# A change to a kernel

A Trainium2 kernel in Tile. Each change is traced through the code before it is run; then its result is given, and at the end why.

## The inputs

From the reference program:

~~~python
D_MODEL = 2048
BATCH = 1
SEQ = 1024
DEPTH = 1
CHUNK = 64
Q_BLOCK = 128
GROUP_W = 512
D_MIX = 4 * GROUP_W
EPS = 1e-6
NEG = -1e30
GMLP_BLOCK = 128
A_GROUPS = 4
A_GDIM = GROUP_W // A_GROUPS
B_HEADS = 8
B_HDIM = GROUP_W // B_HEADS
IDX_HEADS = 8
IDX_DIM = 64
TOPK_MAX = 256
T5_BUCKETS = 32
T5_MAX_DIST = 128
C_HEADS = 4
C_NOPE = 128
C_ROPE = 64
C_VDIM = GROUP_W // C_HEADS
C_QK = C_NOPE + C_ROPE
Q_LORA = 384
KV_LORA = 128
ROPE_BASE = 10000.0
D_HEADS = 8
D_HDIM = GROUP_W // D_HEADS
D_LEFT_CHUNKS = 8
D_BAND = (D_LEFT_CHUNKS + 1) * CHUNK
REL_CLIP = 128
IN_SIZES = (
    GROUP_W, GROUP_W, GROUP_W,
    GROUP_W, B_HDIM, B_HDIM, IDX_HEADS * IDX_DIM, IDX_DIM, IDX_HEADS, GROUP_W,
    Q_LORA, KV_LORA, C_ROPE, GROUP_W,
    GROUP_W, GROUP_W, GROUP_W, GROUP_W,
)
IN_COLS = sum(IN_SIZES)
kernel_name = "chunk_causal_hybrid_head_groups"
_first_inputs = setup_inputs
_narrow_inputs = setup_inputs
~~~

The reference program's inputs, by name, type and shape:

~~~text
x: float32 [1, 1024, 2048]
t5_bias: float32 [32, 8]
norm_g: float32 [1, 2048]
w_in: float32 [1, 2048, 6408]
a_v_gain: float32 [1, 512]
a_ws: float32 [1, 4, 128, 128]
a_bs: float32 [1, 4, 128]
b_q_gain: float32 [1, 64]
b_k_gain: float32 [1, 64]
c_qa_gain: float32 [1, 384]
c_kva_gain: float32 [1, 128]
c_w_qb: float32 [1, 384, 768]
c_w_kvb: float32 [1, 128, 1024]
c_q_gain: float32 [1, 192]
c_k_gain: float32 [1, 192]
d_q_gain: float32 [1, 64]
d_k_gain: float32 [1, 64]
d_rel_bias: float32 [1, 257, 8]
w_out: float32 [1, 2048, 2048]
~~~

## The kernel

This version passes the check below. Parts that the changes do not touch are left out, as marked.

~~~python
import math
from contextlib import ExitStack
import numpy as np
import concourse.bass as bass
import concourse.tile as tile
from concourse import mybir
F32 = mybir.dt.float32
F32R = mybir.dt.float32r
BF16 = mybir.dt.bfloat16
I32 = mybir.dt.int32
AF = mybir.ActivationFunctionType
ALU = mybir.AluOpType
AX = mybir.AxisListType
PSUM = bass.MemoryType.PSUM
P = 128
SEQ = 1024
DM = 2048
KT = DM // P
NB = SEQ // P
# ... lines 20 to 23 left out
A_U, A_V, A_Z = 0, 512, 1024
B_Q, B_K, B_IQ, B_IK, B_Z = 1536, 2048, 2176, 2688, 2760
C_Q, C_KR, C_Z = 3272, 3784, 3848
D_Q, D_K, D_V, D_Z = 4360, 4872, 5384, 5896
GA, GB, GC, GD = 0, 512, 1024, 1536
# ... lines 29 to 48 left out
class Driver:
    def __init__(self):
        self.t = 0.0
        self.threads = []
        self.busy = False
    def spawn(self, gen):
        th = [0.0, gen, None]
        self.threads.append(th)
        return th
# ... lines 58 to 73 left out
    def pump(self):
        if self.busy:
            return
        self.busy = True
        moved = True
        while moved:
            moved = False
            for th in list(self.threads):
                if self.ready(th):
                    if not self.step(th):
                        self.threads.remove(th)
                    moved = True
                    break
        self.busy = False
    def until(self, cond):
        while not cond():
            self.pump()
            if not cond():
                self.t += 0.2
    def window(self, gens, n):
        gens = iter(gens)
        active, more = [], True
        while True:
            while more and len(active) < n:
                g = next(gens, None)
                if g is None:
                    more = False
                else:
                    active.append([self.t, g, None])
            if not active:
                return
            hit = next((th for th in active if self.ready(th)), None)
            if hit is None:
# ... lines 107 to 110 left out
def build(tc, i, out, dbg=None):
    nc = tc.nc
    V, A, T, G, S = nc.vector, nc.scalar, nc.tensor, nc.gpsimd, nc.sync
    ctx = ExitStack()
    pool = lambda name, **kw: tc.tile_pool(name=name, bufs=kw.pop("bufs", 1), **kw)
    hi_prio = tc.high_priority
    drv = Driver()
    done = set()
    x_d, w_in, w_out = i["x"], i["w_in"], i["w_out"]
    dr = {}
# ... lines 121 to 127 stand in the diff
    qd_d = dram("qd_d", [SEQ, 512])
    kd_d = dram("kd_d", [SEQ, 512])
    vd_d = dram("vd_d", [SEQ, 512])
    cl_d = dram("cl_d", [SEQ, 512])
    qk_d = dram("qk_d", [SEQ, 8 * 192])
    vc_d = dram("vc_d", [SEQ, 512])
    av_d = dram("av_d", [SEQ, 512])
    kn_d = dram("kn_d", [SEQ, 64])
    bv_d = dram("bv_d", [SEQ, 64])
    kr_d = dram("kr_d", [SEQ, 64])
    t5_d = dram("t5_d", [8, 384])
    bd_d = dram("bd_d", [8, 384])
    t5_r = dram("t5_r", [8, P, 384])
    bd_r = dram("bd_r", [8, P, 384])
    pt_d = dram("pt_d", [SEQ, DM])
    tp = ctx.enter_context(pool("tp", side="right"))
    cp = ctx.enter_context(pool("cp"))
    sp = ctx.enter_context(pool("sp"))
    wp = ctx.enter_context(pool("wp"))
    pp = ctx.enter_context(pool("pp", space=PSUM))
    pa = ctx.enter_context(pool("pa", space=PSUM))
# ... lines 149 to 151 left out
    def abank(lat):
        while freed[0] > drv.t:
            yield freed[0] - drv.t
        freed.append(drv.t + lat)
        del freed[0]
        return bank()
    def obank():
        return pa.tile([P, 512], F32, tag="po", name="po", bufs=1)
# ... lines 160 to 162 left out
    def tok(ap, c0, n, m=None):
        v = ap.rearrange("(b p) c -> p b c", p=P)[:, :, c0:c0 + n]
        return v if m is None else v[:, 2 * m:2 * m + 2, :]
    def mm(o, l, r, start, stop):
        n = r.free_size()
        drv.t += n * 1.67e-3 if r.dtype == F32 else max(0.107, n * (0.42e-3 if n >= 256 else 1.67e-3))
        T.matmul(o, l, r, start=start, stop=stop, skip_group_check=True)
# ... lines 170 to 172 left out
    def rsqrt(dst, a, t, V=nc.vector):
# ... lines 174 to 184 left out
        V = eng or nc.vector
# ... lines 186 to 194 left out
        V.tensor_reduce(ss, sq, axis=AX.X, op=ALU.add)
        r = rms_scale(ss, m, d)
        V.tensor_tensor(dst, src, r.unsqueeze(2).to_broadcast([P, m, d]), op=ALU.mult)
        V.tensor_tensor(dst, dst, gain[:, None, :].to_broadcast([P, m, d]), op=ALU.mult)
    def split(hi, lo, src):
        A.copy(hi, src)
        V.tensor_tensor(lo, src, hi.bitcast(F32), op=ALU.subtract)
# ... lines 202 to 206 left out
    def split_half(hi, lo, ps, a=0):
# ... lines 208 to 214 left out
        for src, cname, dst, rows, at, o in jobs:
# ... lines 216 to 220 left out
        for src, cname, dst, rows, at, o in jobs:
# ... lines 222 to 228 left out
    def big(tag, name):
        return tp.tile([P, 4, 512], F32R, tag=tag, name=name, bufs=8)
    xh = [[big("th", "xh") for _ in range(2)] for _ in range(4)]
    xl = [[big("tl", "xl") for _ in range(2)] for _ in range(4)]
# ... lines 233 to 236 left out
    with pool("pr") as pr:
# ... lines 238 to 241 left out
        def load_sw(k):
            tag, n, ty = (("wr", 2, F32), ("wh", 3, F32R), ("wl", 3, F32R))[k // 2 % 3]
            raw = wp.tile([P, 2, 256], ty, tag=tag, name="sw", bufs=n).bitcast(F32)
            rows = w_in[k * P:(k + 2) * P]
# ... lines 246 to 248 left out
        def split_sw(k, raw):
            hi = swh[:, k:k + 2, 0:256]
# ... lines 251 to 253 left out
        def small(b, k0=0, k1=KT):
            if k0 == 0:
                banks[b] = pp.tile([P, 512], F32, tag="pp", name="pp", bufs=4)
            po = banks[b]
# ... lines 258 to 264 left out
        def load(b):
            xt = pr.tile([P, KT, P], F32, tag="xt", name="xt", bufs=3)
            for q in range(4):
                S.dma_start(xt[:, 4 * q:4 * q + 4],
                            x_d[b * P:(b + 1) * P, q * 512:(q + 1) * 512].rearrange("p (k c) -> p k c", k=4))
            return [xt[:, 4 * q:4 * q + 4] for q in range(4)]
# ... lines 271 to 277 left out
        def scale(x4, ss, s1, eng=G):
# ... lines 279 to 284 left out
        def flip(b, x4):
            for q in range(4):
# ... lines 287 to 289 left out
                bs = slice((b % 4) * P, (b % 4 + 1) * P)
                split(xh[q][b // 4][:, :, bs], xl[q][b // 4][:, :, bs], ps.rearrange("p (j c) -> p j c", j=4))
        xs = [load(0)]
        S.dma_start(gb, row_bc(i["norm_g"], DM).rearrange("p (k c) -> p k c", k=KT))
        xs.append(load(1))
        S.dma_start(iwr, w_in[:, B_IK + 64:B_IK + 72].rearrange("(k p) c -> p k c", p=P))
        raws = [load_sw(k) for k in range(0, 8, 2)]
        xs.append(load(2))
        raws += [load_sw(k) for k in range(8, KT, 2)]
# ... lines 299 to 301 left out
        scale(*n0, V)
        n1 = sums(xs[1])
        split(swh[:, :, 256:264], swl[:, :, 256:264], iwr)
        jobs = {0: [], 1: [(0, 0, 8), (1, 0, 8)], 2: [(0, 8, KT), (1, 8, KT)]}
        for b in range(NB):
            flip(b, xs[b])
            if b + 3 < NB:
                xs.append(load(b + 3))
            if b == 0:
                scale(*n1, V)
                for k in range(0, 8, 2):
                    split_sw(k, raws[k // 2])
            if b == 1:
                for k in range(8, KT, 2):
                    split_sw(k, raws[k // 2])
            if b + 2 < NB:
                scale(*sums(xs[b + 2]))
            for j in jobs.get(b, [(b - 1, 0, KT)]):
                small(*j)
        guard.__exit__(None, None, None)
        job = bias_tables(pr.tile([P, KT, P], F32, tag="xt", name="xt", bufs=3).rearrange("p k c -> p (k c)"))
        next(job)
# ... lines 324 to 330 stand in the diff
        G.memset(m, 0.0)
        G.memset(m[rows, c0:c0 + 64], NEG)
        return m
    def gain_tile(pl, src, d, name, scale=None, off=0):
        t = pl.tile([P, d], F32, name=name)
        S.dma_start(t, row_bc(src, d, off))
        if scale is not None:
            V.tensor_scalar(t, t, scale, None, op0=ALU.mult)
# ... lines 339 to 342 left out
    def load_w(k, c0):
        early = c0 == B_IQ and k < 4
        with (ExitStack() if early else hi_prio()):
            raw = wp.tile([P, 2, 256], F32, tag="wr", name="wr", bufs=2)
            S.dma_start(raw, w_in[k * P:(k + 2) * P, c0:c0 + 256].rearrange("(k p) c -> p k c", p=P))
            hi = wp.tile([P, 2, 256], F32R, tag="wh", name="wh", bufs=3)
            lo = wp.tile([P, 2, 256], F32R, tag="wl", name="wl", bufs=3)
            A.copy(hi, raw)
            G.tensor_tensor(lo, raw, hi.bitcast(F32), op=ALU.subtract)
        return hi, lo
    def banks4():
        return [pp.tile([P, 512], F32, tag="pp", name="pp", bufs=4) for _ in range(4)]
    def project(c0, evac):
        pss = banks4()
        for k in range(0, KT, 2):
            wh, wl = load_w(k, c0)
            turns = [(kq, b) for kq in range(2) for b in range(NB)]
            if k in (0, KT - 2):
                turns.sort(key=lambda v: (v[1] // 2, v[0], v[1]))
            for kq, b in turns:
                kk = k + kq
                o = pss[b // 2][:, (b % 2) * 256:(b % 2) * 256 + 256]
                h, l = xtok(xh, kk, b), xtok(xl, kk, b)
                mm(o, h, wh[:, kq], kk == 0 and b % 2 == 0, False)
                mm(o, h, wl[:, kq], False, False)
                mm(o, l, wh[:, kq], False, kk == KT - 1 and b % 2 == 1)
                if b % 2:
                    drv.pump()
        for m in range(4):
            evac(m, pss[m].rearrange("p (b c) -> p b c", b=2))
    def project_t(c0, evac, before=None):
        pss = banks4()
        for k in range(0, KT, 2):
            wh, wl = load_w(k, c0)
            turns = [(kq, j, hf) for kq in range(2) for j in range(2) for hf in range(2)]
            if k in (0, KT - 2):
                turns.sort(key=lambda v: (v[1], v[2], v[0]))
            for kq, j, hf in turns:
                kk = k + kq
                o = pss[2 * j + hf]
                cs = slice(j * P, (j + 1) * P)
                h, l = xh[kk // 4][hf][:, kk % 4], xl[kk // 4][hf][:, kk % 4]
                mm(o, wh[:, kq, cs], h, kk == 0, False)
                mm(o, wh[:, kq, cs], l, False, False)
                mm(o, wl[:, kq, cs], h, False, kk == KT - 1)
                drv.pump()
        if before is not None:
            before()
        for j in range(2):
            for hf in range(2):
                evac(j, hf, pss[2 * j + hf])
    def htile():
        return hp.tile([P, 512], F32, tag="hs", name="hs", bufs=5)
    def ttile():
        return hp.tile([P, 512], F32, tag="ht", name="ht", bufs=1)
    pair = lambda t: t.rearrange("p (b c) -> p b c", b=2)
    def stage(m, ps):
        h = pair(htile())
# ... lines 401 to 416 stand in the diff
                h = stage(m, ps)
                if gain is not None:
                    q = pair(ttile())
                    f = lambda t: t.rearrange("p b (h d) -> p (b h) d", d=64)
                    norm_heads(f(h), f(h), f(q), 8, 64, gain)
                S.dma_start(tok(dst, 256 * c, 256, m), h)
            project(c0 + 256 * c, evac)
    def duo(pl, src, c0, n, bufs=1):
        t = pl.tile([P, NB, P], F32, tag="duo", name="duo", bufs=bufs)[:, :, 0:n]
        S.dma_start(t, tok(src, c0, n))
        return t
    def turn(t, f, lat=2.6):
        for hf in range(2):
            ps = yield from abank(lat)
            for j in range(4):
                v = t[:, 4 * hf + j]
                tr(ps[:v.shape[-1], j * P:(j + 1) * P], v)
            f(slice(512 * hf, 512 * hf + 512), ps)
    def softmax(sS, s_lo, pieces, score, add):
        mx = sp.tile([P, 4], F32, tag="mx", name="mx", bufs=6)
        nm = sp.tile([P, 2], F32, tag="nm", name="nm", bufs=6)
        for n, (s0, w) in enumerate(pieces):
            ps = yield from abank(1.4 + 1.1e-3 * w)
            score(ps[:, :w], s0, w)
            V.tensor_tensor_reduce(sS[:, s0 - s_lo:s0 - s_lo + w], ps[:, :w], add(s0, w), 1.0, LOW,
# ... lines 442 to 445 left out
        A.activation(sS[:, :tot], sS[:, :tot], AF.Exp, bias=nm[:, 0:1], accum_out=den[:, 0:1])
        V.reciprocal(den[:, 1:2], den[:, 0:1])
        G.tensor_scalar(sS[:, :tot], sS[:, :tot], den[:, 1:2], 0.5, op0=ALU.mult, op1=ALU.mult)
    def cut(w):
        return [w] if w <= 512 else [(w // 2 + 127) // P * P, w - (w // 2 + 127) // P * P]
    def runs(s0, end, near):
        out_ = []
        if end - near > s0:
            for w in cut(end - near - s0):
                out_.append((s0, w))
# ... lines 456 to 460 left out
        g = pl.tile([P, 256], F32, tag="gs", name="gs", bufs=2)
# ... lines 462 to 468 left out
    def flow(pl, idx, groups, vs, state, fresh):
        yield lambda: state["turned"] == idx
        n, pend = 0, []
        while n < len(groups) or pend:
            if n < len(groups) and state["pend"] < 2:
                part = list(groups[n:n + 2])
                if len(part) == 2 and (part[0][1][1] is None or part[1][1][0] is None):
                    part.reverse()
                ps = yield from abank(2.6)
                ph = pl.tile([P, 512], F32R, tag="ph", name="ph", bufs=2)
                plo = pl.tile([P, 512], F32R, tag="pl", name="pl", bufs=2)
                full = []
                for a, (s, ins, c0) in enumerate(part):
                    for slot, src in enumerate(ins):
                        c = 256 * a + P * slot
                        if src is None:
                            for t in (ph, plo):
                                G.memset(t[:, c:c + P].bitcast(F32), 0.0)
                        else:
                            tr(ps[:, c:c + P], src)
                            full.append(c)
                cs = slice(full[0], full[-1] + P)
                split(ph[:, cs], plo[:, cs], ps[:, cs])
                state["pend"] += 1
                last = max(drv.t + 2.2, pend[-1][0] + 0.9 if pend else 0.0)
                pend.append((last, part, ph, plo))
                n += 2
                if n >= len(groups):
# ... lines 497 to 502 left out
            at, part, ph, plo = pend.pop(0)
            if fresh:
                at = max(at, state["free"])
            if at > drv.t:
                yield at - drv.t
            if fresh:
                state["po"], state["first"], fresh = obank(), True, False
            for a, (s, ins, c0) in enumerate(part):
                o = state["po"][:, c0:c0 + 256]
                mm(o, vs[:, s], ph[:, 256 * a:256 * a + 256], state["first"], False)
# ... lines 513 to 522 stand in the diff
    score = ip.tile([P, SOFF[NB]], F32, name="score")
    ik = ikpool.__enter__()
    ikh = ik.tile([P, SEQ], F32R, name="ikh")
    ikl = ik.tile([P, SEQ], F32R, name="ikl")
    with pool("ik") as kp:
        V.tensor_scalar(iw, so[:, :, 256:264], float(8 ** -0.5) * 0.125, None, op0=ALU.mult)
        for _ in turn(so[:, :, 128:192], lambda s, ps: split_half(ikh[:, s], ikl[:, s], ps)):
            pass
# ... lines 531 to 533 left out
        kq = kp.tile([P, NB, 64], F32, name="kq")
        norm_heads(kn, so[:, :, 0:64], kq, NB, 64, bk_gain)
# ... lines 536 to 539 left out
    for src, dst in ((t5_d, t5_r), (bd_d, bd_r)):
        S.dma_start(dst, bass.AP(src.tensor, src.offset, [[384, 8], [0, P], [1, 384]]))
    iqp = iqpool.__enter__()
    iq_tiles = {}
    def project_iq():
        for c in range(2):
            def evac(j, hf, ps):
                if j == hf == 0:
                    drv.until(lambda: c == 0 or "idx0" in done)
                    for hh in range(4):
                        iq_tiles[4 * c + hh] = iqp.tile([P, SEQ], F32R, tag="iqs", name="iqs", bufs=4)
                s = slice(512 * hf, 512 * hf + 512)
                a, b_ = iq_tiles[4 * c + 2 * j], iq_tiles[4 * c + 2 * j + 1]
                with hi_prio():
                    split(a[0:64, s], a[64:128, s], ps[0:64])
                    split(b_[64:128, s], b_[0:64, s], ps[64:128])
            project_t(B_IQ + 256 * c, evac)
            done.add(("iq", c))
    def index_thread():
        for c in range(2):
            yield lambda: ("iq", c) in done
            yield 3.0
            for b in range(2, NB):
                for hh in range(4):
                    hd = 4 * c + hh
                    s0 = 0
# ... lines 566 to 579 left out
    def topk(ip, maskb):
# ... lines 581 to 585 left out
        R = ip.tile([P, nq], I32, name="R")
        cand = ip.tile([P, nq], I32, name="cand")
        need = ip.tile([P, nq], F32, name="need")
        t1 = ip.tile([P, SEQ], BF16, name="t1")
# ... lines 590 to 592 left out
        def count(b, th, op, other=False):
# ... lines 594 to 603 left out
        V.tensor_scalar(mi, cnt, TOPK, None, op0=ALU.is_lt)
# ... lines 605 to 615 left out
        for b in range(2, NB):
            n = P * (b + 1)
            th = R.bitcast(F32)[:, b - 2:b - 1]
# ... lines 619 to 621 left out
            V.tensor_scalar(e1[:, :n], sc, th, None, op0=ALU.is_equal)
            V.tensor_tensor_scan(cum[:, :n], e1[:, :n], e1[:, :n], 0.0, op0=ALU.add, op1=ALU.max)
            V.scalar_tensor_tensor(e1[:, :n], cum[:, :n], need[:, b - 2:b - 1], e1[:, :n], op0=ALU.is_le, op1=ALU.mult)
            V.tensor_tensor(t1[:, :n], t1[:, :n], e1[:, :n], op=ALU.add)
            V.tensor_scalar(maskb[:, SOFF[b]:SOFF[b] + n], t1[:, :n], -NEG, NEG, op0=ALU.mult, op1=ALU.add)
            yield 5.0
    def b_attention(ap, maskb):
        kkh = ap.tile([P, SEQ], F32R, name="kkh")
        kkl = ap.tile([P, SEQ], F32R, name="kkl")
# ... lines 631 to 635 left out
        state = {"n": 0, "scored": 0, "turned": 0, "pend": 0, "free": 0.0}
        def unit(idx, hp_, b):
            yield lambda: hp_ in heads and state["scored"] == idx and state["turned"] >= idx - 1
            gs, qs = heads[hp_]
# ... lines 640 to 642 left out
            for a in range(2):
                sS.append(ap.tile([P, SEQ], F32, tag="sS", name="sS", bufs=4))
                if b >= 2:
                    gm = ap.tile([P, 256], F32, tag="gm", name="gm", bufs=2)
                    G.tensor_tensor(gm, gs[a], maskb[:, SOFF[b + 1] - 256:SOFF[b + 1]], op=ALU.add)
                else:
                    gm = gs[a]
                def score_(ps, s0, w):
                    q = qs[a][:, b * P:(b + 1) * P]
                    mm(ps, q, kkh[:, s0:s0 + w], True, False)
                    mm(ps, q, kkl[:, s0:s0 + w], False, True)
                def add_(s0, w):
                    return gm[:, 256 - w:] if s0 + w == W else maskb[:, SOFF[b] + s0:SOFF[b] + s0 + w]
                yield from softmax(sS[a], 0, runs(0, W, near), score_, add_)
            state["scored"] += 1
            yield 3.3 + 3.4 * W / 1024
            groups = [(s, [t[:, s * P:(s + 1) * P] for t in sS], 256 * (b % 2)) for s in range(b + 1)]
            yield from flow(ap, idx, groups, vs, state, b % 2 == 0)
# ... lines 661 to 667 stand in the diff
                f = lambda v, a: v.rearrange("p (b h c) -> p b h c", b=2, h=2)[:, :, a]
                with hi_prio():
                    A.copy(t, po[64:128])
# ... lines 671 to 677 stand in the diff
        def setup(hp_):
            nat = duo(ap, qb_d, P * hp_, P)
            gs = [skew(ap, t5_r, 2 * hp_ + a) for a in range(2)]
            yield 3.5 if hp_ else 10.0
            yield lambda: state["scored"] >= 8 * hp_
            qs = [ap.tile([P, SEQ], F32R, tag="qs", name="qs", bufs=2) for _ in range(2)]
            yield from turn(nat, lambda s, ps: stack2(qs[0][:, s], qs[1][:, s], ps), 4.0)
            yield 2.0
            heads[hp_] = (gs, qs)
# ... lines 687 to 692 left out
        yield from drv.window(units, 4)
    def d_attention(ap):
        state = {"n": 0, "scored": 0, "turned": 0, "pend": 0, "free": 0.0}
        cm = edge_mask(ap, 384, slice(64, 128), 0)
        heads, vals = {}, {}
        def unit(idx, h, m):
# ... lines 699 to 702 left out
            for b in blocks:
                t = ap.tile([P, 640], F32, tag="sS", name="sS", bufs=4)
                lo, end = P * max(0, b - 4), P * (b + 1)
                near = min(end, 256)
                def score_(ps, s0, w):
                    q = qs[:, b * P:(b + 1) * P]
                    mm(ps, q, kh[:, s0:s0 + w], True, False)
                    mm(ps, q, kl[:, s0:s0 + w], False, True)
                def add_(s0, w):
                    if s0 + w == end:
                        return g[:, 256 - w:]
                    return cm[:, 0:w] if b >= 4 else cm[:, 64:64 + w]
                yield from softmax(t, lo, runs(lo, end, near), score_, add_)
                sS.append(t)
                lows.append(lo // P)
            state["scored"] += 1
            yield 4.8
            groups = []
            for s in range(lows[0], blocks[1] + 1):
                ins = [t[:, (s - lo) * P:(s - lo + 1) * P] if lo <= s <= b else None
                       for t, lo, b in zip(sS, lows, blocks)]
                groups.append((s, ins, 256 * (m % 2)))
            yield lambda: h in vals
            yield from flow(ap, idx, groups, vals[h], state, m % 2 == 0)
            if m % 2:
# ... lines 728 to 742 stand in the diff
            nat = duo(ap, kd_d, P * hp_, P)
            yield 3.5
            yield lambda: state["scored"] >= 8 * hp_
            gs = [skew(ap, bd_r, 2 * hp_ + a) for a in range(2)]
            kh = [ap.tile([P, SEQ], F32R, tag="kh", name="kh", bufs=2) for _ in range(2)]
            kl = [ap.tile([P, SEQ], F32R, tag="kl", name="kl", bufs=2) for _ in range(2)]
            def halves(s, ps):
                for a in range(2):
# ... lines 751 to 756 left out
            qs = [ap.tile([P, SEQ], F32R, tag="qs", name="qs", bufs=2) for _ in range(2)]
# ... lines 758 to 760 left out
            for a in range(2):
                heads[2 * hp_ + a] = (gs[a], kh[a], kl[a], qs[a])
# ... lines 763 to 771 left out
        yield from drv.window(units, 4)
    def lora():
        with pool("lw") as lp, ExitStack() as lctx:
# ... lines 775 to 787 left out
            with pool("lr") as lr:
                for k in range(4):
                    raw = lr.tile([P, 1024], F32, tag="lraw", name="lraw", bufs=2)
# ... lines 791 to 801 left out
            def pre(b):
                yield lambda: len(got) + 2 > b
                rows = slice(b * P, (b + 1) * P)
# ... lines 805 to 823 left out
            def main(b):
# ... lines 825 to 827 left out
                rows = slice(b * P, (b + 1) * P)
                ch, cl = ready[b]
                qk = lp.tile([P, 8, 192], F32, tag="qk", name="qk", bufs=2)
                S.dma_start(qk[:, 4, 128:192], kr_d[rows])
                vs = lp.tile([P, 4, P], F32, tag="vs", name="vs", bufs=1)
                for n in range(2):
                    ps = yield from abank(6.0)
                    cs = slice(384 * n, 384 * n + 384)
# ... lines 836 to 840 left out
                for n in range(2):
                    ps = yield from abank(5.0)
                    cs = slice(512 * n, 512 * n + 512)
# ... lines 844 to 866 left out
                t1, t2, t3 = (f[:, 256 * n:256 * n + 256].rearrange("p (h d) -> p h d", d=32) for n in range(3))
                t4 = lp.tile([P, 256], F32, tag="t4", name="t4", bufs=1).rearrange("p (h d) -> p h d", d=32)
# ... lines 869 to 879 left out
    def c_attention(ap):
        state = {"n": 0, "scored": 0, "turned": 0, "pend": 0, "free": 0.0}
# ... lines 882 to 888 left out
        def unit(idx, h, b):
# ... lines 890 to 893 left out
            def score_(ps, s0, w):
# ... lines 895 to 899 left out
                mm(ps, qrs[:, qsl], krl[:, ksl], False, True)
            def add_(s0, w):
                return cm[:, 576 - w:576] if s0 + w == W else cm[:, 0:w]
# ... lines 903 to 907 left out
            while t0 <= b or pend:
                if t0 <= b and state["pend"] < 2:
# ... lines 910 to 914 left out
                    A.copy(pT[:, :tn * P], ps[:, :tn * P])
                    state["pend"] += 1
                    pend.append((drv.t + 1.4, t0, tn, pT))
# ... lines 918 to 925 left out
                at, t1, tn, pT = pend.pop(0)
                if fresh:
                    at = max(at, state["free"])
                if at > drv.t:
                    yield at - drv.t
                if fresh:
                    state["po"], state["first"], fresh = obank(), True, False
                for j in range(tn):
                    mm(state["po"][:, (b % 4) * P:(b % 4 + 1) * P], v[:, t1 + j], pT[:, j * P:(j + 1) * P],
                       state["first"], False)
                    state["first"] = False
                state["pend"] -= 1
# ... lines 938 to 946 stand in the diff
        def setup(h):
            t = nat(192 * h)
            yield 3.5 if h else 13.0
            yield lambda: state["scored"] >= 8 * h
            qnh, qnl, qrs = big1("qnh"), big1("qnl"), big1("qrs")
            yield from turn(t[:, :, 0:128], lambda s, ps: split(qnh[:, s], qnl[:, s], ps))
            yield from turn(t[:, :, 128:192], lambda s, ps: stack(qrs[:, s], ps))
            t = nat(768 + 192 * h)
# ... lines 955 to 958 left out
            yield from turn(t[:, :, 0:128], lambda s, ps: split(knh[:, s], knl[:, s], ps))
# ... lines 960 to 970 left out
        yield from drv.window(units, 4)
    def a_mix(ap):
# ... lines 973 to 980 left out
        ps = yield from abank(1.6)
        for g in range(4):
            tr(ps[:, g * P:(g + 1) * P], ws[:, g])
        A.copy(wT, ps.rearrange("p (g i) -> p g i", g=4))
        G.memset(wT[64:128, :, 0:64], 0.0)
        grp = ug_d.rearrange("(g p) t -> p g t", p=P)
        def unit(b):
            rows = slice(b * P, (b + 1) * P)
# ... lines 989 to 999 left out
            for g in range(4):
                mm(ps[:, g * P:(g + 1) * P], vt[:, g * P:(g + 1) * P], wT[:, g], g == 0, g == 3)
# ... lines 1002 to 1004 left out
            S.dma_start(grp[:, :, rows], f(t))
        yield from drv.window([unit(b) for b in range(NB)], 3)
    def mixers():
# ... lines 1008 to 1010 left out
        mpool = pool("mk", side="right")
# ... lines 1012 to 1015 left out
        yield lambda: "bq" in done
# ... lines 1017 to 1019 left out
        done.add("yb")
        yield lambda: "cq" in done
        yield from lora()
        yield lambda: "dz" in done
        yield 14.0
        with pool("da") as ap:
            yield from d_attention(ap)
        done.add("yd")
        yield lambda: "cz" in done
        with pool("ca") as ap:
            yield from c_attention(ap)
        done.add("yc")
        yield lambda: "au" in done
        with pool("aa") as ap:
# ... lines 1034 to 1055 stand in the diff
        project(C_Q + 256 * c, evac)
# ... lines 1057 to 1111 stand in the diff
                    split_y(kt, S2, a11)
                    split_y(kt, S1, a22)
# ... lines 1114 to 1130 stand in the diff
        S.dma_start(t, w_out[r0:r0 + 256, c0:c0 + 512].rearrange("(k p) c -> p k c", p=P))
        return t[:, :, 0:256], t[:, :, 256:512]
    def split_w(src):
        hi = wp.tile([P, 2, 256], F32R, tag="wh", name="wh", bufs=3)
        lo = wp.tile([P, 2, 256], F32R, tag="wl", name="wl", bufs=3)
        A.copy(hi, src)
        G.tensor_tensor(lo, src, hi.bitcast(F32), op=ALU.subtract)
        return hi, lo
    def product(pss, at, ws, start):
        for h in range(2):
            wh, wl = ws[h]
            turns = [(kq, j) for kq in range(2) for j in range(4)]
# ... lines 1143 to 1149 stand in the diff
                mm(o, yl, wh[:, kq], False, False)
    def rows_of(t, jp):
        return slice(512 * t + 256 * jp, 512 * t + 256 * jp + 256)
    def out_unit(g1, g2, c0, src, dst, rp, last):
        cs = slice(c0, c0 + 512)
        ks1 = [load_wo(g1, h, c0) for h in range(2)]
        ks2 = [load_wo(g2, h, c0) for h in range(2)]
        res = {}
        for jp in range(2):
            for t in range(2):
                res[t, jp] = rp.tile([P, 2, 512], F32, tag="xr", name="xr", bufs=4)
                S.dma_start(res[t, jp], src[rows_of(t, jp), cs].rearrange("(j p) c -> p j c", p=P))
        ws = {}
        with hi_prio():
            ws["b11"] = [split_w(b11) for b11, _ in ks1]
            t2 = []
            for (b11, b12), (_, b22) in zip(ks1, ks2):
                t2.append(op.tile([P, 2, 256], F32, tag="t2", name="t2", bufs=2))
                V.tensor_tensor(b11, b12, b11, op=ALU.subtract)
                V.tensor_tensor(t2[-1], b22, b11, op=ALU.subtract)
            ws["t2"] = [split_w(t) for t in t2]
            ws["t1"] = [split_w(b11) for b11, _ in ks1]
            ws["b21"] = [split_w(b21) for b21, _ in ks2]
            for (_, b12), (_, b22) in zip(ks1, ks2):
                V.tensor_tensor(b12, b22, b12, op=ALU.subtract)
            ws["t3"] = [split_w(b12) for _, b12 in ks1]
            for (b21, _), t in zip(ks2, t2):
                V.tensor_tensor(b21, b21, t, op=ALU.subtract)
            ws["t4"] = [split_w(b21) for b21, _ in ks2]
            ws["b22"] = [split_w(b22) for _, b22 in ks2]
# ... lines 1180 to 1182 left out
        def add(t, n, pss):
            for jp in range(2):
                o = res[t, jp][:, :, 256 * n:256 * n + 256]
                V.tensor_tensor(o, o, f(pss[jp]), op=ALU.add)
        product(X, A11, ws["b11"], True)
        for jp in range(2):
            p1 = rp.tile([P, 512], F32, tag="p1", name="p1", bufs=2)
            A.copy(p1, X[jp])
            for t, n in ((0, 1), (1, 1), (1, 0)):
                o = res[t, jp][:, :, 256 * n:256 * n + 256]
                V.tensor_tensor(o, o, f(p1), op=ALU.add)
        product(Y, S2, ws["t2"], True)
        add(0, 1, Y)
        product(Z, S1, ws["t1"], True)
        add(1, 1, Z)
        product(X, A12, ws["b21"], False)
        add(0, 0, X)
        product(Y, S3, ws["t3"], False)
        add(1, 1, Y)
        add(1, 0, Y)
        product(W, A22, ws["t4"], True)
        add(1, 0, W)
        product(Z, S4, ws["b22"], False)
        def store(t, jp, n0, n1):
            cs = slice(c0 + 256 * n0, c0 + 256 * n1)
            S.dma_start(dst[rows_of(t, jp), cs].rearrange("(j p) c -> p j c", p=P),
                        res[t, jp][:, :, 256 * n0:256 * n1])
        for jp in range(2):
            store(1, jp, 0, 2)
        if last:
            for jp in range(2):
                store(0, jp, 0, 1)
        add(0, 1, Z)
        for jp in range(2):
# ... lines 1217 to 1225 stand in the diff
            out_unit(g1, g2, 512 * c, x_d if n == 0 else pt_d, pt_d if n == 0 else out, rp, n == 1 and c == 3)
    if dbg is not None:
        for k, v in dbg.items():
            S.dma_start(v, dr[k])
    ctx.close()
_SHAPES = {
    "x": (1024, 2048), "t5_bias": (32, 8), "norm_g": (1, 2048), "w_in": (2048, 6408), "a_v_gain": (1, 512),
    "a_ws": (4, 128, 128), "a_bs": (4, 128), "b_q_gain": (1, 64), "b_k_gain": (1, 64), "c_qa_gain": (1, 384),
# ... lines 1234 to 1240 left out
def kernel(**inputs):
# ... lines 1242 to 1246 left out
    given.update(shape_constants())
# ... lines 1248 to 1250 left out
    out = nc.dram_tensor("out_0", (SEQ, DM), F32, kind="ExternalOutput").ap()
    trace(nc, aps, out)
    r = run_bass_kernel_spmd(nc, [arrays], core_ids=[0])
    return r.results[0]["out_0"].reshape(1, SEQ, DM)
~~~

## The check

Each version is built for the chip and then run in the instruction-level simulator with its race detector on. The run must end, and the outputs must be finite and agree with the reference within bounds. A version can fail by a data race, a semaphore race, a deadlock, NaN or inf, wrong values, a read of memory that it has not written, or a refusal by the build. The simulator fills memory that was never written with NaN and refuses most reads of bytes that still belong to an earlier tile. Tile gives a tile its slot at its first write; tiles of one tag take their slots in the order in which the code first writes them, while other ready work may be reordered; a deadlock over slots is found when the kernel is built.

## Change 1, to the kernel above

~~~diff
--- before.py
+++ after.py
@@ -121,7 +121,8 @@
     def dram(name, shape):
         dr[name] = tc.dram_tile(shape, F32, name=name)
         return dr[name]
-    sz_d = dram("sz_d", [2048, SEQ])
+    xs_d = dram("xs_d", [2, 7, 512, 512])
+    ct_d = dram("ct_d", [2560, SEQ])
     y_d = dram("y_d", [2048, SEQ])
     ug_d = dram("ug_d", [512, SEQ])
     qb_d = dram("qb_d", [SEQ, 512])
@@ -324,7 +325,7 @@
         next(job)
         small(NB - 1)
     cp = ctx.enter_context(pool("cq"))
-    hctx, yctx = ExitStack(), ExitStack()
+    hctx = ExitStack()
     hp = hctx.enter_context(pool("hp"))
     def edge_mask(pl, n, rows, c0):
         m = pl.tile([P, n], F32, name="em")
@@ -401,16 +402,6 @@
         with hi_prio():
             A.copy(h, ps)
         return h
-    def project_gate(c0, g0):
-        for c in range(2):
-            def evac(j, hf, ps):
-                h = htile()
-                with hi_prio():
-                    A.activation(h, ps, AF.Tanh, scale=0.5)
-                    V.scalar_tensor_tensor(h, h, 1.0, ps, op0=ALU.add, op1=ALU.mult)
-                r0 = g0 + 256 * c + P * j
-                S.dma_start(sz_d[r0:r0 + P, 512 * hf:512 * hf + 512], h)
-            project_t(c0 + 256 * c, evac)
     def project_heads(c0, dst, gain):
         for c in range(2):
             def evac(m, ps):
@@ -513,10 +504,6 @@
                 state["first"] = False
                 mm(o, vs[:, s], plo[:, 256 * a:256 * a + 256], False, False)
             state["pend"] -= 1
-    def gate(pl, row, c0, n):
-        z = pl.tile([P, n], F32, tag="z", name="z", bufs=1)
-        S.dma_start(z, sz_d[row:row + P, c0:c0 + n])
-        return z
     SOFF = {b: sum(P * (c + 1) for c in range(2, b)) for b in range(2, NB + 1)}
     ipool, ikpool, iqpool = pool("ip"), pool("ikk"), pool("iq")
     ip = ipool.__enter__()
@@ -661,7 +648,6 @@
             if b % 2:
                 po = state["po"]
                 row = GB + P * hp_
-                z = gate(ap, row, P * (b - 1), 256)
                 t = ap.tile([P, 512], F32, tag="yt", name="yt", bufs=1)[0:64]
                 y = ap.tile([P, 256], F32, tag="y", name="y", bufs=1)
                 state["free"] = drv.t + 2.8
@@ -671,7 +657,6 @@
                     for a in range(2):
                         V.tensor_tensor(y[64 * a:64 * a + 64].rearrange("p (b c) -> p b c", b=2),
                                         f(po[0:64], a), f(t, a), op=ALU.add)
-                V.tensor_tensor(y, y, z, op=ALU.mult)
                 S.dma_start(y_d[row:row + P, P * (b - 1):P * (b + 1)], y)
             state["n"] += 1
         heads = {}
@@ -728,15 +713,12 @@
                 po = state["po"]
                 r0, c0 = 64 * (h % 2), 512 * (m // 2)
                 row = GD + 64 * h
-                z = ap.tile([P, 512], F32, tag="z", name="z", bufs=1)
-                S.dma_start(z[r0:r0 + 64], sz_d[row:row + 64, c0:c0 + 512])
                 t = ap.tile([P, 512], F32, tag="yt", name="yt", bufs=1)[0:64]
                 y = ap.tile([P, 512], F32, tag="y", name="y", bufs=1)
                 state["free"] = drv.t + 2.8
                 with hi_prio():
                     A.copy(t, po[64:128])
                     V.tensor_tensor(y[r0:r0 + 64], po[0:64], t, op=ALU.add)
-                V.tensor_tensor(y[r0:r0 + 64], y[r0:r0 + 64], z[r0:r0 + 64], op=ALU.mult)
                 S.dma_start(y_d[row:row + 64, c0:c0 + 512], y[r0:r0 + 64])
             state["n"] += 1
         def setup(hp_):
@@ -938,9 +920,9 @@
             if b % 4 == 3:
                 state["free"] = drv.t + 1.6
                 row, c0 = GC + P * h, P * (b - 3)
-                z = gate(ap, row, c0, 512)
                 y = ap.tile([P, 512], F32, tag="y", name="y", bufs=1)
-                V.tensor_tensor(y, state["po"], z, op=ALU.mult)
+                with hi_prio():
+                    A.copy(y, state["po"])
                 S.dma_start(y_d[row:row + P, c0:c0 + 512], y)
             state["n"] += 1
         heads = {}
@@ -1034,22 +1016,58 @@
             yield from a_mix(ap)
         done.add("am")
     drv.spawn(mixers())
-    def gelu2(ps, r):
-        t, h = r(ttile()), r(htile())
-        with hi_prio():
-            A.copy(h, ps)
+    def gelu2(ps, r, h=None):
+        t = r(ttile())
+        if h is None:
+            h = r(htile())
+            with hi_prio():
+                A.copy(h, ps)
         A.activation(t, h, AF.Square)
         V.tensor_scalar(t, t, 0.044715, 1.0, op0=ALU.mult, op1=ALU.add)
         V.tensor_tensor(t, t, h, op=ALU.mult)
         A.activation(t, t, AF.Tanh, scale=math.sqrt(2.0 / math.pi))
         V.scalar_tensor_tensor(h, t, 1.0, h, op0=ALU.add, op1=ALU.mult)
         return h
+    PRODUCTS = A11, S2, S1, A12, S3, A22, S4 = range(7)
+    def store_x():
+        yield 30.0
+        for chunk in range(2):
+            for kt in range(4):
+                def put(at, t):
+                    S.dma_start(xs_d[chunk, at, P * kt:P * kt + P], t)
+                def block(k, hf):
+                    t = htile()
+                    h, l = (v[2 * chunk + k][hf][:, kt].bitcast(F32) for v in (xh, xl))
+                    G.tensor_tensor(t, h, l, op=ALU.add)
+                    return t
+                a11, a21 = block(0, 0), block(0, 1)
+                yield 5.0
+                put(A11, a11)
+                t = htile()
+                G.tensor_tensor(t, a11, a21, op=ALU.subtract)
+                put(S3, t)
+                yield 5.0
+                a22 = block(1, 1)
+                put(A22, a22)
+                G.tensor_tensor(a21, a21, a22, op=ALU.add)
+                put(S1, a21)
+                yield 5.0
+                t = htile()
+                G.tensor_tensor(t, a21, a11, op=ALU.subtract)
+                put(S2, t)
+                a12 = block(1, 0)
+                put(A12, a12)
+                yield 5.0
+                a21 = htile()
+                G.tensor_tensor(a21, a12, t, op=ALU.subtract)
+                put(S4, a21)
+                yield 5.0
+        done.add("xt")
+    drv.spawn(store_x())
     project_iq()
     project_heads(B_Q, qb_d, bq_gain)
-    project_gate(B_Z, GB)
     done.add("bq")
     project_heads(D_V, vd_d, None)
-    project_gate(D_Z, GD)
     for c in range(2):
         def evac(m, ps):
             S.dma_start(tok(cl_d, 256 * c, 256, m), stage(m, ps))
@@ -1057,55 +1075,25 @@
     done.add("cq")
     project_heads(D_K, kd_d, dk_gain)
     project_heads(D_Q, qd_d, dq_gain)
-    done.add("dz")
-    project_gate(C_Z, GC)
-    done.add("cz")
+    done.update(("dz", "cz"))
+    drv.until(lambda: "xt" in done)
     for c in range(2):
         def evac(m, ps):
             S.dma_start(tok(av_d, 256 * c, 256, m), gelu2(ps, pair))
         project(A_V + 256 * c, evac)
-    for c in range(2):
-        def evac(j, hf, ps):
-            r0 = 256 * c + P * j
-            S.dma_start(ug_d[r0:r0 + P, 512 * hf:512 * hf + 512], gelu2(ps, lambda t: t))
-        project_t(A_U + 256 * c, evac)
-    done.add("au")
-    yp = None
-    for c in range(2):
-        def evac(j, hf, ps):
-            r0, cs = 256 * c + P * j, slice(512 * hf, 512 * hf + 512)
-            t = yp.tile([P, 512], F32, tag="ug", name="ug", bufs=4)
-            S.dma_start(t, ug_d[r0:r0 + P, cs])
-            h = htile()
-            with hi_prio():
-                A.activation(h, ps, AF.Tanh, scale=0.5)
-                V.scalar_tensor_tensor(h, h, 1.0, ps, op0=ALU.add, op1=ALU.mult)
-                V.tensor_tensor(h, h, t, op=ALU.mult)
-            S.dma_start(y_d[GA + r0:GA + r0 + P, cs], h)
-        def before():
-            nonlocal yp
-            if yp is None:
-                drv.until(lambda: "am" in done and not drv.threads)
-                yp = yctx.enter_context(pool("yp"))
-        project_t(A_Z + 256 * c, evac, before)
-    A11, S2, S1, A12, S3, A22, S4 = (0, 0), (0, 1), (0, 2), (0, 3), (1, 0), (1, 1), (1, 2)
-    op = ctx.enter_context(pool("op", side="right"))
     slots = {}
     def split_y(kt, at, src):
-        hi, lo = (t[:, at[1]] for t in slots[kt][at[0]])
-        split(hi, lo, src)
-    def load_y(g, kt):
-        t = op.tile([P, SEQ], F32, tag="ys", name="ys", bufs=3)
-        S.dma_start(t, y_d[512 * g + P * kt:512 * g + P * (kt + 1)])
-        return t
-    def prepare(g1, g2, part):
-        for kt in range(4):
-            slots.setdefault(kt, {})[part] = (big("th", "yh"), big("tl", "yl"))
+        split(*(t[:, kt] for t in slots[at]), src)
+    def renew(ats):
+        for at in ats:
+            slots[at] = (big("th", "yh"), big("tl", "yl"))
+    def prepare(load, part):
+        renew((S3, A22, S4) if part else (A11, S2, S1, A12))
         with hi_prio():
             if part == 0:
                 for kt in range(4):
-                    q, r = load_y(g1, kt), load_y(g2, kt)
-                    a11, a21, a12, a22 = q[:, 0:512], q[:, 512:1024], r[:, 0:512], r[:, 512:1024]
+                    a11, a21 = load(0, kt)
+                    a12, a22 = load(1, kt)
                     split_y(kt, A11, a11)
                     V.tensor_tensor(a22, a21, a22, op=ALU.add)
                     V.tensor_tensor(a11, a22, a11, op=ALU.subtract)
@@ -1114,17 +1102,138 @@
                     split_y(kt, A12, a12)
                 return
             for kt in range(4):
-                q = load_y(g1, kt)
-                V.tensor_tensor(q[:, 0:512], q[:, 0:512], q[:, 512:1024], op=ALU.subtract)
-                split_y(kt, S3, q[:, 0:512])
+                a11, a21 = load(0, kt)
+                V.tensor_tensor(a11, a11, a21, op=ALU.subtract)
+                split_y(kt, S3, a11)
             for kt in range(4):
-                r = load_y(g2, kt)
-                a12, a22 = r[:, 0:512], r[:, 512:1024]
+                a12, a22 = load(1, kt)
                 split_y(kt, A22, a22)
                 V.tensor_tensor(a12, a12, a22, op=ALU.subtract)
-                for t in slots[kt][1]:
-                    V.tensor_tensor(a12, a12, t[:, S3[1]].bitcast(F32), op=ALU.add)
+                for t in slots[S3]:
+                    V.tensor_tensor(a12, a12, t[:, kt].bitcast(F32), op=ALU.add)
                 split_y(kt, S4, a12)
+    def prepare_x(chunk):
+        renew(PRODUCTS)
+        with hi_prio():
+            for n, at in enumerate(PRODUCTS):
+                hi, lo = slots[at]
+                S.dma_start(lo.bitcast(F32), xs_d[chunk, n].rearrange("(k p) c -> p k c", p=P))
+                for kt in range(4):
+                    split(hi[:, kt], lo[:, kt], lo[:, kt].bitcast(F32))
+    def split_t(src):
+        hi, lo = (wp.tile([P, 4, P], F32R, tag=tag, name=tag, bufs=3) for tag in ("wh", "wl"))
+        A.copy(hi, src)
+        G.tensor_tensor(lo, src, hi.bitcast(F32), op=ALU.subtract)
+        return hi, lo
+    def half_unit(chunk, c0, row, raw, acc, evac):
+        k1, k2 = (raw[:, 2 * k:2 * k + 2].rearrange("p a c -> p (a c)").rearrange("p (k c) -> p k c", k=4)
+                  for k in range(2))
+        with hi_prio():
+            for k, t in ((0, k1), (1, k2)):
+                r0 = 1024 * chunk + 512 * k
+                S.dma_start(t, w_in[r0:r0 + 512, c0:c0 + 256].rearrange("(k p) c -> p k c", p=P))
+            b11, b12, b21, b22 = k1[:, :, 0:P], k1[:, :, P:256], k2[:, :, 0:P], k2[:, :, P:256]
+            t2 = wp.tile([P, 512], F32, tag="wr", name="t2", bufs=2).rearrange("p (k c) -> p k c", k=4)
+            w = {"b11": split_t(b11)}
+            V.tensor_tensor(b11, b12, b11, op=ALU.subtract)
+            V.tensor_tensor(t2, b22, b11, op=ALU.subtract)
+            w["t2"] = split_t(t2)
+            w["t1"] = split_t(b11)
+            w["b21"] = split_t(b21)
+            V.tensor_tensor(b12, b22, b12, op=ALU.subtract)
+            w["t3"] = split_t(b12)
+            V.tensor_tensor(b21, b21, t2, op=ALU.subtract)
+            w["t4"] = split_t(b21)
+            w["b22"] = split_t(b22)
+        rows = [slice(row + P * n, row + P * n + P) for n in range(2)]
+        if chunk:
+            for t in range(2):
+                for n in range(2):
+                    S.dma_start(acc[:, 2 * t + n], ct_d[rows[n], 512 * t:512 * t + 512])
+        a, b, c, d = banks4()
+        c11, c12, c21, c22 = (acc[:, n] for n in range(4))
+        def product(o, at, wn, start):
+            wh, wl = w[wn]
+            for kt in range(4):
+                h, l = (t[:, kt] for t in slots[at])
+                mm(o, wh[:, kt], h, start and kt == 0, False)
+                mm(o, wh[:, kt], l, False, False)
+                mm(o, wl[:, kt], h, False, False)
+                drv.pump()
+        def add(o, x, ps):
+            with hi_prio():
+                V.tensor_tensor(o, x, ps, op=ALU.add)
+        product(a, A11, "b11", True)
+        p1 = wp.tile([P, 512], F32, tag="wr", name="p1", bufs=2)
+        with hi_prio():
+            A.copy(p1, a)
+            if chunk:
+                for o in (c12, c22, c21):
+                    G.tensor_tensor(o, o, p1, op=ALU.add)
+        base = (lambda o: o) if chunk else (lambda o: p1)
+        product(c, S2, "t2", True)
+        add(c12, base(c12), c)
+        product(b, S1, "t1", True)
+        add(c22, base(c22), b)
+        product(a, A12, "b21", False)
+        if chunk:
+            add(c11, c11, a)
+        else:
+            with hi_prio():
+                A.copy(c11, a)
+        product(c, S3, "t3", False)
+        add(c22, c22, c)
+        add(c21, base(c21), c)
+        product(d, A22, "t4", True)
+        add(c21, c21, d)
+        product(b, S4, "b22", False)
+        add(c12, c12, b)
+        for n, t in ((0, 0), (1, 1), (0, 1), (1, 0)):
+            o, ts = acc[:, 2 * t + n], slice(512 * t, 512 * t + 512)
+            if chunk:
+                evac(o, P * n, ts)
+            else:
+                S.dma_start(ct_d[rows[n], ts], o)
+    def gate_with(src, s0, y0):
+        def evac(o, r0, ts):
+            y, h = htile(), htile()
+            S.dma_start(y, src[s0 + r0:s0 + r0 + P, ts])
+            A.activation(h, o, AF.Tanh, scale=0.5)
+            V.scalar_tensor_tensor(h, h, 1.0, o, op0=ALU.add, op1=ALU.mult)
+            V.tensor_tensor(h, h, y, op=ALU.mult)
+            S.dma_start(y_d[y0 + r0:y0 + r0 + P, ts], h)
+        return evac
+    def gelu_u(u0):
+        def evac(o, r0, ts):
+            S.dma_start(ug_d[u0 + r0:u0 + r0 + P, ts], gelu2(None, lambda t: t, o))
+        return evac
+    groups = []
+    for c in range(2):
+        groups.append((A_U + 256 * c, gelu_u(256 * c), "av"))
+    for c0, g0, need in ((B_Z, GB, "yb"), (D_Z, GD, "yd"), (C_Z, GC, "yc")):
+        for c in range(2):
+            groups.append((c0 + 256 * c, gate_with(y_d, g0 + 256 * c, g0 + 256 * c), need))
+    for c in range(2):
+        groups.append((A_Z + 256 * c, gate_with(ug_d, 256 * c, GA + 256 * c), "am"))
+    done.add("av")
+    for chunk in range(2):
+        prepare_x(chunk)
+        raw = tp.tile([P, 4, 512], F32, tag="tl", name="raw", bufs=8)
+        acc = tp.tile([P, 4, 512], F32, tag="th", name="acc", bufs=8)
+        for n, (c0, evac, need) in enumerate(groups):
+            if chunk:
+                drv.until(lambda: need in done)
+            half_unit(chunk, c0, 256 * n, raw, acc, evac)
+            if chunk and n == 1:
+                done.add("au")
+    drv.until(lambda: not drv.threads)
+    op = ctx.enter_context(pool("op", side="right"))
+    def load_y(gs):
+        def load(k, kt):
+            t = op.tile([P, SEQ], F32, tag="ys", name="ys", bufs=3)
+            S.dma_start(t, y_d[512 * gs[k] + P * kt:512 * gs[k] + P * (kt + 1)])
+            return t[:, 0:512], t[:, 512:1024]
+        return load
     def load_wo(g, h, c0):
         t = op.tile([P, 2, 512], F32, tag="wo", name="wo", bufs=6)
         r0 = 512 * g + 256 * h
@@ -1143,7 +1252,7 @@
             if h == 1:
                 turns.sort(key=lambda v: (v[1] // 2, v[0], v[1]))
             for kq, j in turns:
-                yh, yl = (t[:, at[1], j * P:(j + 1) * P] for t in slots[2 * h + kq][at[0]])
+                yh, yl = (t[:, 2 * h + kq, j * P:(j + 1) * P] for t in slots[at])
                 o = pss[j // 2][:, 256 * (j % 2):256 * (j % 2) + 256]
                 mm(o, yh, wh[:, kq], start and h == kq == 0 and j % 2 == 0, False)
                 mm(o, yh, wl[:, kq], False, False)
@@ -1217,9 +1326,8 @@
             store(0, jp, int(last), 2)
     for n, (g1, g2) in enumerate(((1, 3), (2, 0))):
         for part in range(2):
-            prepare(g1, g2, part)
+            prepare(load_y((g1, g2)), part)
         if n == 0:
-            yctx.close()
             hctx.close()
             rp = ctx.enter_context(pool("rp"))
         for c in range(4):
~~~

### Trace

1. The hunks in order.
- DRAM: `sz_d` goes; `xs_d` [2,7,512,512] and `ct_d` [2560,1024] come. `yctx` goes.
- `project_gate` and `gate` go. The B and D units drop the `z` tile and its multiply; the C unit evacuates by `A.copy(y, state["po"])`.
- `gelu2` gains `h`. The thread `store_x` fills `xs_d` through tag `hs` (5 bufs).
- The gate projections and the A_U/A_Z `project_t` calls go. An `until("xt")` is added before A_V.
- `slots` is now keyed by product: [P,4,512] tiles in `th`/`tl`.
- New: `prepare_x`, `split_t`, `half_unit`, `gate_with`, `gelu_u` and a loop of 2 chunks × 10 groups. These use `wh`, `wl`, `wr`, `pp`, `th` and `tl`.
- `op` opens later, and the final product indexes `slots[at]`.

2. Leftover names. The uses of `gate` were the B, D and C units, all edited. The uses of `sz_d` were in `gate`, `project_gate` and the D unit, all removed. `A11...S4` are now the integers 0..6. The output `product` reads `t[:, 2*h+kq, ...] for t in slots[at]`, and `split_y` writes `t[:, kt] for t in slots[at]`, so kt = 2h+kq agrees.

3. Does `store_x` save the right blocks? `xh[q][hf][:, kt]` holds contraction rows 512q+128kt and tokens 512hf onward. For chunk 0, kt 0: a11 = xh[0][0], a21 = xh[0][1], a22 = xh[1][1], a12 = xh[1][0], with the first index the token half. S3 = a11-a21, S1 = a21+a22, S2 = S1-a11, S4 = a12-S2. The last trip, chunk 1, kt 3, reads q = 2 and 3 and writes rows 384..511. Each `put` follows its producer. The `put(S1, a21)` source is not overwritten, because the later `a21 = htile()` is a new tile. All 14 planes are covered.

4. Can `hs` lock up while `store_x` keeps tiles over yields? Kept over a yield are a11 and a21, later t and a12. Within a step, a22 or t makes three. Main code needs one `hs` tile at a time (`stage`, or `gelu2` plus `ht`), and each ends at its DMA. At every allocation at most three tiles have a reader still to be emitted, under 5. `gate_with` takes two, but only after `until("xt")`.

5. Does the x data outlive its readers? The last `xtok` use is the A_V projection, emitted before `prepare_x(0)`. The old 8+8 tiles give way to 7 hi + `acc` in `th` and 7 lo + `raw` in `tl`, exactly 8 each. Chunk 1 takes 7+1 again: its first writes need only chunk 0 tiles, whose last readers are all emitted by then. In the output stage 4+3 = 7 are live. Every tile is 8192 bytes per partition, so the slots fit.

6. `prepare_x`: the DMA fills `lo` as F32; `split(hi[:, kt], lo[:, kt], lo[:, kt].bitcast(F32))` copies to hi, then writes lo = lo - hi in place with identical addresses. The matmul reads both only as F32R results of ACT and VectorE. `"(k p) c -> p k c"` puts row 128kt+p at [p,kt], matching `put`.

7. Weights in `half_unit`. `raw[:, 0:2]` is 1024 floats, viewed as 4×256; `raw[:, 2:4]` is the same for k2. b11 becomes T1 = b12-b11 after its split; t2 = b22-T1; b12 becomes b22-b12; b21 becomes b21-t2 after its own split. The seven splits and seven products share one order: b11, t2, t1, b21, t3, t4, b22.

8. Do 7 splits on 3 `wh` slots deadlock? The fourth split waits for the A11 product. That product needs b11, the x tiles and a `pp` bank from the previous unit. That bank's readers need p1 and `acc`, none of which depend on this unit's fourth split. No cycle. For `wr` the order is t2(n), p1(n), t2(n+1). t2(n) frees after `V.tensor_tensor(b21, b21, t2, ...)`, p1(n) after the c21 add; p1(n) itself waits on p1(n-1) or t2(n), both backed by earlier work. Closed.

9. Sums in chunk 0. a = P1, copied to p1. c = P6, so c12 = p1+P6. b = P5, so c22 = p1+P5. a += P2, so c11 = P1+P2. c += P7, so c22 += P6+P7 and c21 = p1+P6+P7. d = P4' = a22(b21-t2), so c21 += d. b += P3, so c12 += P5+P3. All four are the Winograd results with the sign folded into t4. In chunk 1 p1 is added by GpSimd from SBUF to c12, c22 and c21, and the rest accumulates on the loaded `acc`. Each 512-float product fills one bank. Starts are on a, c, b, d first products only. By the Trainium skill's PSUM page, a matmul without the first flag adds where bits are set, and engine reads leave the bits alone, so continuing bank a after `A.copy(p1, a)` is sound.

10. Output layout: out partition = weight column, free = token. `acc[:, 2*t+n]` holds token half t and column half n; c12 is index 1 (t 0, n 1). `ct_d` rows are 256·group + 128n, last 2304+128..2559, within 2560. Chunk 1 reads the same slices that chunk 0 wrote; they are DRAM tiles, so the dependency is tracked.

11. Are `y_d` and `ug_d` written before the gates read them? B groups wait for "yb", D "yd", C "yc", A_Z "am". "au" is added after chunk 1's n == 1, when both A_U groups are stored and `av_d` is already written. `mixers` needs only the two `("iq", c)` flags, bq, cq, dz and cz before that, all set, so the `until` calls end. The read-then-write of one `y_d` slice goes y load, multiply, store, a tracked chain. Columns match: group c0+256c+r0 gates row g0+256c+r0. The factor (tanh(z/2)+1)z is unchanged, as is the 0.5 in `softmax`.

12. Operands: `V.tensor_tensor(o, x, ps)` has one PSUM input; GpSimd touches only SBUF. B's `y` is filled in both 64-partition halves before its DMA; D stores only the half it wrote; C's copy fills all 512 columns. In `gelu2(None, ..., o)`, `h` is the acc slice, updated in place and then stored; the next unit's acc load waits for that store.

13. Pools: `yp` vanishes and the `z` tiles too, so the left side shrinks. `op` opens after `not drv.threads`. `hctx.close()` comes after every `htile` user. The lines of `mixers` that close `mk` are left out, but the condition for opening `op` is no weaker.

14. Weighing: no step left a fault. Riskiest is the reuse of `th`/`tl` with all 8 slots taken, closed by `renew(PRODUCTS)` plus one `raw` and one `acc`, each replaced only after its last reader is emitted. Next is the gate's read of `y_d`, closed by `drv.until(lambda: need in done)`. Residual risks are rounding from x rebuilt as h+l and a builder limit not visible here. The forecast is a pass.

Verdict before the run: it passes the check (chance of passing: 82 in 100).

### Result

The version passed the check. It also gave the right result on a Trainium2 chip.

## Why change 1 passed

A near version deadlocked:

~~~text
DeadlockException: Deadlock detected!
Tile qk_11997 (needed by I-11998, InstDMACopy from kernel.py::813) is waiting for a slot of tag 'qk' (without tag= or offset=, a tile's tag is its name) of pool 'lp' (bufs=2); all of that tag's slots are held by qk_11350, qk_11775.
Tile raw_11610 (needed by I-11612, InstDMACopy from kernel.py::1109) is waiting for a slot of tag 'tl' of pool 'tp' (bufs=8); all of that tag's slots are held by yl_11451, yl_11453, yl_11455, yl_11457, yl_11531, yl_11533, yl_11535, yl_11537.
[cut]
~~~

From that version to this one (the hunks that bear on the fault; 4 others are left out):

~~~diff
--- before.py
+++ after.py
@@ -1057,12 +1082,12 @@
             S.dma_start(tok(av_d, 256 * c, 256, m), gelu2(ps, pair))
         project(A_V + 256 * c, evac)
-    A11, S2, S1, A12, S3, A22, S4 = (0, 0), (0, 1), (0, 2), (0, 3), (1, 0), (1, 1), (1, 2)
     slots = {}
     def split_y(kt, at, src):
-        hi, lo = (t[:, at[1]] for t in slots[kt][at[0]])
-        split(hi, lo, src)
+        split(*(t[:, kt] for t in slots[at]), src)
+    def renew(ats):
+        for at in ats:
+            slots[at] = (big("th", "yh"), big("tl", "yl"))
     def prepare(load, part):
-        for kt in range(4):
-            slots.setdefault(kt, {})[part] = (big("th", "yh"), big("tl", "yl"))
+        renew((S3, A22, S4) if part else (A11, S2, S1, A12))
         with hi_prio():
             if part == 0:
@@ -1085,15 +1110,15 @@
                 split_y(kt, A22, a22)
                 V.tensor_tensor(a12, a12, a22, op=ALU.subtract)
-                for t in slots[kt][1]:
-                    V.tensor_tensor(a12, a12, t[:, S3[1]].bitcast(F32), op=ALU.add)
+                for t in slots[S3]:
+                    V.tensor_tensor(a12, a12, t[:, kt].bitcast(F32), op=ALU.add)
                 split_y(kt, S4, a12)
-    def load_x(chunk):
-        def load(k, kt):
-            r0 = 1024 * chunk + 512 * k + P * kt
-            ts = htile(), htile()
-            for hf, t in enumerate(ts):
-                S.dma_start(t, xt_d[r0:r0 + P, 512 * hf:512 * hf + 512])
-            return ts
-        return load
+    def prepare_x(chunk):
+        renew(PRODUCTS)
+        with hi_prio():
+            for n, at in enumerate(PRODUCTS):
+                hi, lo = slots[at]
+                S.dma_start(lo.bitcast(F32), xs_d[chunk, n].rearrange("(k p) c -> p k c", p=P))
+                for kt in range(4):
+                    split(hi[:, kt], lo[:, kt], lo[:, kt].bitcast(F32))
     def split_t(src):
         hi, lo = (wp.tile([P, 4, P], F32R, tag=tag, name=tag, bufs=3) for tag in ("wh", "wl"))
@@ -1193,9 +1218,7 @@
     done.add("av")
     for chunk in range(2):
-        for part in range(2):
-            prepare(load_x(chunk), part)
-        if chunk == 0:
-            raw = tp.tile([P, 4, 512], F32, tag="tl", name="raw", bufs=8)
-            acc = tp.tile([P, 4, 512], F32, tag="th", name="acc", bufs=8)
+        prepare_x(chunk)
+        raw = tp.tile([P, 4, 512], F32, tag="tl", name="raw", bufs=8)
+        acc = tp.tile([P, 4, 512], F32, tag="th", name="acc", bufs=8)
         for n, (c0, evac, need) in enumerate(groups):
             if chunk:
~~~

The tight place is the `tl`/`th` space: `bufs=8` each, holding x products, `raw` and `acc` through all ten groups of a chunk. `half_unit` reads every product in every group, so no x tile can be given up before the last group.

In this version a slot pair belongs to one product: `renew(PRODUCTS)` makes seven `yh` and seven `yl`, each `[P, 4, 512]` with kt as the plane. `raw` is then the eighth `tl` tile and `acc` the eighth `th` tile. In chunk 1 the replaced tiles' last readers are already emitted.

The near version kept a pair per kt and part, `slots.setdefault(kt, {})[part]`. That is 4 × 2 = 8 pairs for 28 used planes out of 32, the fourth plane of each part-1 tile being idle. `raw` was a ninth `tl` tile. The message says this directly: `raw_11610` waits for tag `tl`, whose slots are held by eight `yl` tiles. Their later readers need weights loaded into `raw`, so none frees. `acc` faces the same count in `th`, though the printed message does not show it. The `qk` wait is likely a consequence, but the message is cut and does not show the link.

The rule, that a tag has only `bufs` slots and a held slot is not reused until its readers are done, comes from the message and the code.

The trace in hindsight. The forecast was right. Step 5 decided it: seven hi tiles plus `acc` and seven lo tiles plus `raw`, exactly 8 per tag, with chunk 1 taking over tiles whose readers are already emitted. The recount agrees, as do 8192 bytes per tile, the three live `hs` tiles in step 4, the Winograd sums in step 9 and the last `ct_d` row 2559 in step 10. One detail of step 2 is false: the D unit did not call `gate`; it made its own `z` tile and read `sz_d` directly. The diff removes those lines too, so the step's conclusion holds. Step 13 rested partly on the left-out lines of `mixers` that close `mk`. The result settles that doubt, and the doubts about rounding of x rebuilt as h+l and about a builder limit.

To carry over. When long-lived tiles are regrouped and extra tiles join their tags, count whole tiles live across the full consuming loop against `bufs`, including partly used ones, not the planes that are really needed.
